# A change to a kernel

A Trainium2 kernel in raw Bass. Each change is traced through the code before it is run; then its result is given, and at the end why.

## The inputs

From the reference program:

~~~python
D_MODEL = 1024
BATCH = 1
SEQ = 1024
DEPTH = 1
RWKV_HEADS = 8
RWKV_HEAD_DIM = 64
RWKV_WIDTH = RWKV_HEADS * RWKV_HEAD_DIM
DECAY_LORA = 64
AAA_LORA = 64
GATE_LORA = 128
RWKV_COLS = 3 * RWKV_WIDTH + DECAY_LORA + AAA_LORA + GATE_LORA
GN_EPS = 64e-5
CONV_WIDTH = 512
CONV_GROUPS = 8
CONV_K = 31
CONV_COLS = 2 * CONV_WIDTH
GATE_COLS = 2 * D_MODEL
IN_COLS = RWKV_COLS + CONV_COLS + GATE_COLS
LN_EPS = 1e-5
RMS_EPS = 1e-6
PEER_HEADS = 8
N_KEYS = 128
N_EXPERTS = N_KEYS * N_KEYS
PEER_QDIM = 128
PEER_HALF = PEER_QDIM // 2
PEER_TOPK = 16
PEER_CHUNK = 128
PLE_DIM = 256
kernel_name = 'hybrid_rwkv7_conformer_peer'
_drawn_inputs = setup_inputs
def setup_inputs(seed: int = 0) -> dict:
    key = jax.random.key(seed)
    ks = jax.random.split(key, 32)
    L, D = DEPTH, D_MODEL
    n = lambda k, shape, scale: jax.random.normal(k, shape, jnp.float32) * scale
    gain = lambda k, shape: 1.0 + 0.05 * jax.random.normal(k, shape, jnp.float32)
    return {
        'x': n(ks[0], (BATCH, SEQ, D), 1.0),
        'p': n(ks[1], (DEPTH, BATCH, SEQ, PLE_DIM), 1.0),
        'norm_mix_g': gain(ks[2], (L, D)),
        'w_in': n(ks[3], (L, D, IN_COLS), D ** -0.5),
        'rwkv_mu': jax.random.uniform(ks[4], (L, RWKV_COLS), jnp.float32),
        'rwkv_w0': jax.random.uniform(ks[5], (L, RWKV_WIDTH), jnp.float32, -6.0, 0.0),
        'rwkv_w_up': n(ks[6], (L, DECAY_LORA, RWKV_WIDTH), 0.1),
        'rwkv_a0': n(ks[7], (L, RWKV_WIDTH), 0.5),
        'rwkv_a_up': n(ks[8], (L, AAA_LORA, RWKV_WIDTH), 0.5 * AAA_LORA ** -0.5),
        'rwkv_g_up': n(ks[9], (L, GATE_LORA, RWKV_WIDTH), GATE_LORA ** -0.5),
        'rwkv_k_k': 0.85 + n(ks[10], (L, RWKV_WIDTH), 0.05),
        'rwkv_k_a': gain(ks[11], (L, RWKV_WIDTH)),
        'rwkv_r_k': n(ks[12], (L, RWKV_HEADS, RWKV_HEAD_DIM), 0.1),
        'rwkv_lnx_g': gain(ks[13], (L, RWKV_WIDTH)),
        'rwkv_lnx_b': n(ks[14], (L, RWKV_WIDTH), 0.01),
        'rwkv_w_o': n(ks[15], (L, RWKV_WIDTH, D), RWKV_WIDTH ** -0.5),
        'conv_dw_w': n(ks[16], (L, CONV_K, CONV_WIDTH), CONV_K ** -0.5),
        'conv_dw_b': n(ks[17], (L, CONV_WIDTH), 0.01),
        'conv_ln_g': gain(ks[18], (L, CONV_WIDTH)),
        'conv_ln_b': n(ks[19], (L, CONV_WIDTH), 0.01),
        'conv_w_o': n(ks[20], (L, CONV_WIDTH, D), CONV_WIDTH ** -0.5),
        'w_out': n(ks[21], (L, D, D), D ** -0.5),
        'norm_ffn_g': gain(ks[22], (L, D)),
        'peer_w_q': n(ks[23], (L, D, PEER_HEADS * PEER_QDIM), D ** -0.5),
        'peer_sub_keys': n(ks[24], (L, PEER_HEADS, 2, N_KEYS, PEER_HALF), PEER_HALF ** -0.5),
        'peer_u': n(ks[25], (L, N_EXPERTS, D), D ** -0.5),
        'peer_v': n(ks[26], (L, N_EXPERTS, D), 0.5),
        'ple_w_proj': n(ks[27], (L, PLE_DIM, D), PLE_DIM ** -0.5),
        'ple_norm_g': gain(ks[28], (L, D)),
        'ple_w_gate': n(ks[29], (L, D, D), D ** -0.5),
        'final_norm_g': gain(ks[30], (D,)),
    }
def setup_inputs(seed=0):
    import zlib
    import numpy as np
    out = dict(_drawn_inputs(seed))
    spreads = {}
    factors = {'rwkv_lnx_b': 4.638, 'conv_dw_b': 3.223, 'conv_ln_b': 4.412, 'ple_norm_g': 6.457}
    for name, (base, spread) in spreads.items():
        noise = np.random.default_rng([zlib.crc32(name.encode()), seed]).standard_normal(out[name].shape)
        drawn = base * np.exp(spread * noise) if base else spread * noise
        out[name] = __import__('jax').numpy.asarray(drawn.astype(out[name].dtype))
    for name, factor in factors.items():
        out[name] = (out[name] * factor).astype(out[name].dtype)
    return out
~~~

## The kernel

This version passes the check below. Parts that the changes do not touch are left out, as marked.

~~~python
from contextlib import ExitStack, contextmanager
import numpy as np
import concourse.bass as bass
from concourse import mybir
F32 = mybir.dt.float32
U32 = mybir.dt.uint32
ALU = mybir.AluOpType
ACT = mybir.ActivationFunctionType
AX = mybir.AxisListType
P = 128
D = 1024
T = 1024
KT = D // P
NT = T // P
HALF = 512
# ... lines 16 to 18 left out
PAIRS = RW // P
# ... lines 20 to 25 left out
GATE_TILES = 2 * D // P
# ... lines 27 to 38 left out
COL, _n = {}, 0
for _name, _rows in VECS:
    COL[_name] = _n
# ... lines 42 to 52 left out
def col(tile, i):
    return tile[:, ds(i, 1)]
# ... lines 55 to 57 left out
    def sem(name):
        taken.append(nc.alloc_semaphore(name))
        return taken[-1]
# ... lines 61 to 64 left out
    def __init__(self, eng, sem, turn=0, each=0, start=0):
        self.eng, self.sem, self.turn, self.each, self.start, self.k = eng, sem, turn, each, start, 0
# ... lines 67 to 72 left out
    def wait(self, k=None):
# ... lines 74 to 79 left out
UW, VW, LW, RINGS = 4, 5, 4, 12
TOGETHER, LAST_TOGETHER = 1, 4
KS = TOPK // 2
SLOTS = NSEL
# ... lines 84 to 91 left out
MIX_AT = 66
# ... lines 93 to 97 left out
AHEAD_T, BEHIND_T, LATE_T = 2 * P, 2 * P, 4 * P
BLOCKS = ((AHEAD_T, BEHIND_T), (AHEAD_T + BEHIND_T, LATE_T))
BLOCK_COLS = [slice(first - AHEAD_T, first - AHEAD_T + size) for first, size in BLOCKS]
W_Q_PARTS = (slice(5, KT), slice(0, 2), slice(2, 5))
COL_TILES = RWKV_TILES + 2 * CONV_TILES + GATE_TILES
# ... lines 103 to 108 left out
AHEAD_COLS = sum(IN_GAPS.values()) // GATE_STEPS
GATE_T = P + BEHIND_T
# ... lines 111 to 114 left out
CHUNKS = 2
LOW, HIGH = slice(0, P // 2), slice(P // 2, P)
SUM_ROWS = [((slice(0, P), slice(0, P)),), ((LOW, HIGH), (HIGH, LOW))]
SUMS = [sum(len(r) for r in SUM_ROWS[:h]) for h in range(NH + 1)]
TAIL_AT, TAIL_SPAN, EARLY_TAILS = 4, 20, NT - 1 - LAG
def token_at(k):
# ... lines 121 to 146 stand in the diff
def head_slot(h):
# ... lines 148 to 171 left out
def column(m):
    if m < 2:
        return 3 * PAIRS + m
    if m < RWKV_TILES:
        return m - 2
    if m < RWKV_TILES + 2 * CONV_TILES:
        i, is_input = divmod(m - RWKV_TILES, 2)
        return RWKV_TILES + i + (0 if is_input else CONV_TILES)
    first = RWKV_TILES + 2 * CONV_TILES
    return first + (m - first + KT) % GATE_TILES
def kind(m):
    if m < RWKV_TILES:
        return "z"
    if m < RWKV_TILES + 2 * CONV_TILES:
        return "conv" if (m - RWKV_TILES) % 2 else "conv gate"
    return "gate"
def outputs_until(m):
    return sum(kind(i) in ("z", "conv") for i in range(m))
# ... lines 190 to 196 left out
def stores_until(m):
    return m - sum(kind(i) == "conv gate" for i in range(m))
def behind_tile(i):
# ... lines 200 to 205 stand in the diff
        return 0
# ... lines 207 to 210 left out
def behind_products(s):
    done, total = (sum(behind_weight(i) for i in range(n)) for n in (s, SLOTS))
    first = AHEAD_COLS * GATE_STEPS
    n = len(BEHIND_STEPS) - first
    return range(first + n * done // total, first + n * (done + behind_weight(s)) // total)
def late_room(s):
    if HEAVY[0] <= s < FILLED[0] or FILLED[1] <= s < MIX_AT + 32 or MIX_AT + 38 <= s < MIX_AT + 48:
# ... lines 218 to 224 stand in the diff
        n = min(room, KT - i % KT)
        at_[g] = range(i, i + n)
# ... lines 227 to 234 left out
def late_done(t, s, behind=0):
    return [i // KT for i in LATE.get(t * SLOTS + s - behind, range(0)) if i % KT == KT - 1]
def late_chunks_done(t, s):
    return [2 * i // KT for i in LATE.get(t * SLOTS + s, range(0)) if i % (KT // 2) == KT // 2 - 1]
def product_slot(k):
    return MIX_AT + 8 + k // 2 if k < KT else MIX_AT + 15 + (k - KT) // 2
# ... lines 241 to 249 stand in the diff
        return [s]
    steps = [BEHIND_STEPS[a] for a in behind_products(s)]
    return [i for i, j in steps if j == (GATE_STEPS if kind(behind_tile(i)) == "gate" else KT) - 1]
# ... lines 253 to 261 left out
def trunk(nc, io, dram):
    with ExitStack() as ctx:
        def buf(name, shape, dt=F32):
            return ctx.enter_context(nc.sbuf_tensor(name, shape, dt))
        sem = ctx.enter_context(semaphores(nc))
# ... lines 267 to 269 left out
        vec, cw, pc = buf("e_vec", [P, NVEC]), buf("e_cw", [P, TAPS * CONV_TILES]), buf("e_pc", [P, PAIRS, NC])
        wa_up, g_up = buf("e_wa_up", [P, RW]), buf("e_g_up", [P, RW])
        w_out, w_q = buf("e_w_out", [P, KT, D]), buf("e_w_q", [P, KT, D])
        w_ple, w_proj = w_out, w_q[:, 0:PLE // P, :]
        keys = buf("e_keys", [P, PH, NKEY])
        g_fin = w_q[:, PLE // P, :]
# ... lines 276 to 279 left out
        def part(at_, n, pattern=None, **sizes):
# ... lines 281 to 288 left out
        ring = [flat_zb[:, i * PAIRS * P:(i + 1) * PAIRS * P].rearrange("p (i t) -> p i t", i=PAIRS) for i in range(6)]
# ... lines 290 to 298 left out
        actT, qT = buf("e_actT", [P, KT, P]), buf("e_qT", [P, PH, P])
# ... lines 300 to 313 stand in the diff
        ahead = flat_q[:, 0:KT * AHEAD_T].rearrange("p (k t) -> p k t", k=KT)
        behind = v[:, 1:3, :].rearrange("p a d -> p (a d)").rearrange("p (k t) -> p k t", k=KT)
        late = late_x[:, :, :].rearrange("p a d -> p (a d)").rearrange("p (k t) -> p k t", k=KT)
# ... lines 317 to 323 left out
            return flat_q[:, taken - n:taken]
# ... lines 325 to 335 stand in the diff
        b_sum = a_rstd[:, AHEAD_T:]
        first_gates = [gt, a_rstd]
# ... lines 338 to 341 left out
        st = buf("e_stats", [P, 8])
# ... lines 343 to 358 left out
        pd = psum("e_pd", [P, D])
        acc = psum("e_acc", [P, D])
        ps, pl = psum("e_ps", [P, HALF]), psum("e_pl", [P, LATE_T])
        c = psum("e_c", [P, D])
# ... lines 363 to 384 stand in the diff
        s_rp, s_ra, s_rv = sem("e_rec_step_in_psum"), sem("e_rec_copied"), sem("e_rec_combined")
        s_gin, s_ring = sem("e_mixer_gate_in"), [sem(f"e_mixer_weights_in{i}") for i in range(RINGS)]
        s_wu, s_cg = sem("e_mixer_weights_used"), sem("e_conv_gated")
        s_mean, s_cen, s_ysq = sem("e_y_mean"), sem("e_y_centred"), sem("e_y_squared")
        s_yvar, s_yvinv, s_yrstd = sem("e_y_variance"), sem("e_y_variance_inverted"), sem("e_y_rstd")
        s_ys, s_y = sem("e_y_step"), sem("e_y_ready")
# ... lines 391 to 397 stand in the diff
        s_qps, s_qT, s_sc = sem("e_q_in_psum"), sem("e_qT_ready"), sem("e_scores_in_psum")
        s_head, s_topk = sem("e_head_copied"), sem("e_head_used")
        s_k, s_idx = sem("e_topk_step"), sem("e_indices_ready")
# ... lines 401 to 407 stand in the diff
        s_hhin, s_hh, s_h2 = sem("e_tile_h_in"), sem("e_tile_summed"), sem("e_tile_sum_out")
# ... lines 409 to 413 left out
# ... lines 414 to 438 stand in the diff
                stored(n, RWKV_TILES)
                sp.dma_start(zin, dram["z"][n]).then_inc(s_zin, 16)
            def conv_load(n):
# ... lines 442 to 458 stand in the diff
                if k == RINGS - 1:
# ... lines 460 to 465 stand in the diff
                    sp.wait_ge(s_ctr, n)
# ... lines 467 to 478 stand in the diff
                sp.wait_ge(s_ctr, after)
# ... lines 480 to 493 stand in the diff
                    sp.dma_start(xt, dram["h2"][m]).then_inc(s_tin, 16)
                if m < NT - 1:
                    p_load(m)
            def p_load(m):
# ... lines 498 to 501 left out
                sp.dma_start(pt, io["pT"][m]).then_inc(s_ptin, 16)
            def out_store(m):
# ... lines 504 to 513 stand in the diff
# ... lines 514 to 547 left out
            def block_store(b, m, src, s_stored):
                first, size = BLOCKS[b]
                n = slice(first // P, (first + size) // P)
                if kind(m) == "z":
                    sp.dma_start(dram["z"][n, :, column(m), :].rearrange("n p t -> p n t"), src.rearrange("p (n t) -> p n t", t=P))\
                        .then_inc(s_stored, 16)
                elif kind(m) == "conv":
                    sp.dma_start(dram["hconv"][column(m) - RWKV_TILES, :, PADT + first:PADT + first + size], src).then_inc(s_stored, 16)
                else:
                    if b == 0:
                        n = slice(first // P - 1, (first + size) // P)
                    sp.dma_start(dram["gates"][n, :, column(m) - RWKV_TILES - 2 * CONV_TILES, :].rearrange("n p t -> p n t"),
                                 src.rearrange("p (n t) -> p n t", t=P)).then_inc(s_stored, 16)
            def behind_store(i):
                m, o = behind_tile(i), behind_stores_until(i)
                if kind(m) == "z":
# ... lines 564 to 576 stand in the diff
            for m in range(UW):
                ahead_w(m)
            for x, (first, size) in zip((behind, late), BLOCKS):
# ... lines 580 to 613 left out
            for t in range(NT + LAG + 1):
                for s in range(SLOTS):
                    if t == 0:
# ... lines 617 to 621 left out
                        if s == SLOTS - 1:
# ... lines 623 to 628 stand in the diff
                    for m in late_done(t, s, 2):
                        if kind(m) != "conv gate":
# ... lines 631 to 635 left out
                    if t + 1 < NT:
# ... lines 637 to 646 stand in the diff
# ... lines 647 to 654 left out
        def _(pool):
# ... lines 656 to 695 left out
# ... lines 696 to 707 stand in the diff
                    pool.wait_ge(s_bm, COL_TILES)
            def gather_u(n, j):
# ... lines 710 to 723 stand in the diff
                for s in range(SLOTS):
                    if v_at(t, s):
# ... lines 726 to 732 stand in the diff
        def _(pe):
# ... lines 734 to 834 left out
            def product(lhs, w, kt, h, out):
                for k in range(kt):
                    last = pe.matmul(out[:, h * HALF:(h + 1) * HALF], lhs[:, k, :], w[:, k, h * HALF:(h + 1) * HALF],
# ... lines 838 to 847 stand in the diff
# ... lines 848 to 963 left out
            def tail_turned(m):
# ... lines 965 to 968 left out
                if m:
# ... lines 970 to 976 stand in the diff
# ... lines 977 to 1066 left out
            def behind_product(a):
# ... lines 1068 to 1075 stand in the diff
                        pe.wait_ge(s_bf[i % 2], i // 2)
                    else:
                        pe.wait_ge(s_af[i % 2], COL_TILES // 2)
# ... lines 1079 to 1086 left out
                if j == (GATE_STEPS if gate else KT) - 1:
                    last.then_inc(s_bm, 1)
            def late_product(i):
                m, k = divmod(i, KT)
# ... lines 1091 to 1096 stand in the diff
                if in_half == KT // 2 - 1:
                    last.then_inc(s_lu, 1)
# ... lines 1099 to 1151 left out
        def _(act):
# ... lines 1153 to 1245 left out
            def ahead_out(m):
# ... lines 1247 to 1253 left out
                if kind(m) == "conv gate":
                    if m > RWKV_TILES:
                        act.wait_ge(s_af[1], m // 2)
                    act.activation(a_cg, src, ACT.Sigmoid).then_inc(s_af[m % 2], 1)
                if kind(m) == "gate":
                    g = m - RWKV_TILES - 2 * CONV_TILES
# ... lines 1260 to 1273 stand in the diff
                    act.wait_ge(s_asum, KT)
                if k >= 3:
                    act.wait_ge(s_bsum, k - 2)
                into = a_sq[k % 2] if k else b_sum
# ... lines 1278 to 1321 stand in the diff
            def y_root(n):
                act.wait_ge(s_yvinv, n + 1)
                act.activation(yrstd, yrstd, ACT.Sqrt).then_inc(s_yrstd, 1)
# ... lines 1325 to 1448 left out
                            if kind(behind_tile(i)) != "conv":
# ... lines 1450 to 1474 left out
        def _(dve):
# ... lines 1476 to 1633 left out
            def block_variance():
                dve.wait_ge(s_bsum, KT)
                view = b_sum
                for b, cols in enumerate(BLOCK_COLS):
# ... lines 1638 to 1667 stand in the diff
# ... lines 1668 to 1720 left out
            def front_rstd(n):
                at_ = rstd_at(n)
                if n >= 2:
# ... lines 1724 to 1730 stand in the diff
# ... lines 1731 to 1903 left out
                dve.scalar_tensor_tensor(out=ahead[:, k, :], in0=ahead[:, k, :], scalar=col(vec, COL["mix_g"] + k),
                                         in1=a_rstd[:, 0:AHEAD_T], op0=ALU.mult, op1=ALU.mult).then_inc(s_aT, 1)
            dve.tensor_scalar(omm[:, :], vec[:, COL["mu"]:COL["mu"] + RWKV_TILES], -1.0, 1.0, ALU.mult, ALU.add).then_inc(s_aT, 1)
# ... lines 1907 to 1922 left out
            for t in range(NT + LAG + 1):
                if t < NT:
                    dve.wait_ge(s_c, t + 1)
                for s in range(SLOTS):
# ... lines 1927 to 1948 left out
                    if t == 0 and s:
# ... lines 1950 to 1955 stand in the diff
# ... lines 1956 to 1959 left out
def program(nc, io, out):
    dram = {"z": nc.dram_tensor("shifted_projection", (NT, P, RWKV_TILES, P), F32).ap(),
            "hconv": nc.dram_tensor("conv_input", (CONV_TILES, P, PADT + T), F32).ap(),
            "gates": nc.dram_tensor("mixer_gates", (NT, P, GATE_TILES, P), F32).ap(),
            "h": nc.dram_tensor("h_after_mixer", (NT, P, D), F32).ap(),
            "h2": nc.dram_tensor("h_after_experts", (NT, P, D), F32).ap(),
            "out": out}
    trunk(nc, io, dram)
VEC_INPUTS = dict(mu="rwkv_mu", w0="rwkv_w0", a0="rwkv_a0", k_k="rwkv_k_k", k_a="rwkv_k_a", r_k="rwkv_r_k",
# ... lines 1969 to 1977 left out
    vec = np.concatenate([a[VEC_INPUTS[name]][0].reshape(-1, P) for name, _ in VECS]).T
# ... lines 1979 to 1987 left out
        "w_c": column_tiles(a["conv_w_o"][0]),
        "w_out": row_tiles(a["w_out"][0]),
        "w_q": row_tiles(a["peer_w_q"][0]),
        "w_ple": row_tiles(a["ple_w_gate"][0]),
        "w_proj": row_tiles(a["ple_w_proj"][0]),
# ... lines 1993 to 2003 left out
    arrays, io = {}, {}
# ... lines 2005 to 2007 left out
        io[name] = nc.dram_tensor(f"in_{name}", a.shape, mybir.dt.from_np(a.dtype), kind="ExternalInput").ap()
# ... lines 2009 to 2012 left out
~~~

## The check

Each version is built for the chip and then run in the instruction-level simulator with its race detector on. The run must end, and the outputs must be finite and agree with the reference within bounds. A version can fail by a data race, a semaphore race, a deadlock, NaN or inf, wrong values, a read of memory that it has not written, or a refusal by the build. The simulator fills memory that was never written with NaN and refuses most reads of bytes that still belong to an earlier tile. The race detector takes semaphore waits and drains, with what follows from them, as order. Queue order serves between TensorE's matmuls and transposes, except in the row-tile case below; on another engine it does not order a compute instruction's write after an earlier compute instruction's read, whatever the distance. It also counts as data races, when nothing orders them, two engines on one PSUM bank and 32-partition quadrant, reads included; two matmuls from different row tiles of one tiling mode into one bank and quadrant; and two Pool instructions in which different Q7 cores both read or both write the same 16 partitions, the cores being counted from each operand's start partition. A wait on an engine's compute instruction covers its earlier compute instructions. Most reads of SBUF or PSUM bytes last written under another tensor's name are refused, padding included.

## Change 1, to the kernel above

~~~diff
--- before.py
+++ after.py
@@ -121,26 +121,54 @@
     return (P // LANES) * (k % LANES) + k // LANES
 def strip_of(lane, h):
     return lane ^ (2 * h)
-MORE_AT = 3 * SLOTS + 64
+ROWS = UW + VW + LW + 2
+KEPT_FROM, LAST_AT = 4, 6 * SLOTS + MIX_AT + 30
+KEPT_RING = (0, 1, 2, 3, 4, 5, 9, 10)
+MORE_AT, PARK_AT = 3 * SLOTS + 64, SLOTS - 12
 U_FIRST, V_FIRST = list(range(UW)), list(range(UW, UW + VW - 1))
+V_MORE = V_FIRST + [UW + VW - 1]
 U_LATER = U_FIRST + [UW + VW, UW + VW + 1]
-V_LATER = V_FIRST + [UW + VW - 1, UW + VW + 2, UW + VW + 3]
+V_LATER = V_MORE + [UW + VW + 2, UW + VW + 3]
+LATE_ROWS = list(range(UW + VW, UW + VW + LW))
+GATE_ROW, X_ROW = ROWS - 2, ROWS - 1
+GATES_AT, X_AT = MIX_AT, MIX_AT + 18
+LENT = {GATE_ROW: [(1, SLOTS, SLOTS + GATES_AT - 12), (2, SLOTS + MIX_AT + 40, 2 * SLOTS + GATES_AT - 12),
+                   *((t, (t - 1) * SLOTS + MIX_AT + 40, t * SLOTS + GATES_AT - 12) for t in range(3, NT - 1))],
+        X_ROW: [(1, SLOTS, SLOTS + X_AT - 12), *((t, t * SLOTS + 26, t * SLOTS + X_AT - 12) for t in range(2, NT - 1))]}
+LENT_TO = {GATE_ROW: "v", X_ROW: "v"}
+def lent_now(g, kind):
+    return [i for i in LENT if LENT_TO[i] == kind and any(first <= g < end for _, first, end in LENT[i])]
 def gather_rows():
-    free_from, turns, held = [-1] * (UW + VW + LW), [0] * (UW + VW + LW), [None] * (UW + VW + LW)
-    u_rows, v_rows = [], []
+    free_from, turns, held = [-1] * ROWS, [0] * ROWS, [None] * ROWS
+    u_rows, v_rows, last_use = [], [], {}
     def take(g, among, kind, m, rows):
         i = min(among, key=lambda b: free_from[b])
         turns[i] += 1
         rows.append((i, turns[i], held[i]))
         free_from[i], held[i] = g, (kind, m)
+        for period, first, end in LENT.get(i, ()):
+            if first <= g < end:
+                last_use[i, period] = (kind, m)
     for g in range(NT * SLOTS + V_LAG):
+        for i in LENT:
+            for period, first, _ in LENT[i]:
+                if g == first:
+                    held[i] = ("lent", period)
         if g >= V_LAG:
-            among = V_FIRST if g < MORE_AT else V_LATER if g < NT * SLOTS else V_LATER + U_LATER
+            more = V_FIRST if g < MORE_AT else V_MORE
+            among = more + lent_now(g, "v") if g < LAST_AT else V_LATER if g < NT * SLOTS else V_LATER + U_LATER
             take(g, among, "v", g - V_LAG, v_rows)
+        if g == LAST_AT:
+            for i in LATE_ROWS:
+                held[i] = ("mixed", NT - 1)
+        if g == PARK_AT:
+            parked_after = max(held[i][1] for i in LATE_ROWS) + 1
+            for i in LATE_ROWS:
+                held[i] = None
         if g < NT * SLOTS:
-            take(g, U_FIRST if g < MORE_AT else U_LATER, "u", g, u_rows)
-    return u_rows, v_rows
-U_ROWS, V_ROWS = gather_rows()
+            take(g, U_FIRST + LATE_ROWS if g < PARK_AT else U_FIRST + lent_now(g, "u") if g < LAST_AT else U_LATER, "u", g, u_rows)
+    return u_rows, v_rows, parked_after, last_use
+U_ROWS, V_ROWS, PARKED_AFTER, LAST_USE = gather_rows()
 def v_at(t, s):
     q = t * SLOTS + s - V_LAG
     return divmod(q, NSEL) if 0 <= q < NT * NSEL else None
@@ -200,6 +228,9 @@
     return (i + FIRST_GATE) % COL_TILES
 def behind_stores_until(i):
     return i - sum(kind(behind_tile(j)) == "conv gate" for j in range(i))
+OUTS = 4
+def stored_of(outs, r):
+    return (outs - r + OUTS - 1) // OUTS
 BEHIND_STEPS = [(i, j) for i in range(COL_TILES) for j in range(GATE_STEPS if kind(behind_tile(i)) == "gate" else KT)]
 def behind_weight(s):
     if not BEHIND_AT <= s < BEHIND_END:
@@ -218,7 +249,7 @@
         return 0
     return 2 if 10 <= s < REC_AT or s >= MIX_AT + 48 else 1
 def late_slots():
-    at_, g, i = {}, SLOTS + 2, 0
+    at_, g, i = {}, SLOTS + KT + 3, 0
     first = g
     while i < COL_TILES * KT:
         room = late_room(g % SLOTS) if g >= first else 0
@@ -241,9 +272,14 @@
 def ring_slot(n, k):
     return MIX_AT if k < RINGS else product_slot(k - RINGS)
 def ring_turn(n, k):
-    i = k % RINGS
-    return i, n * (2 if i < 2 * KT - RINGS else 1) + k // RINGS + 1
+    def uses(n):
+        return [j % RINGS for j in range(2 * KT)] if n < KEPT_FROM else list(KEPT_RING)
+    j = k if n < KEPT_FROM else k - KT
+    i = uses(n)[j]
+    return i, sum(uses(m).count(i) for m in range(n)) + uses(n)[:j + 1].count(i)
 def ring_loads_at(n, s):
+    if n >= KEPT_FROM:
+        return list(range(KT, 2 * KT)) if s == MIX_AT else []
     return [k for k in range(2 * KT) if s == ring_slot(n, k)]
 def behind_done(s):
     if s < AHEAD_COLS:
@@ -300,14 +336,16 @@
         mixt = actT
         p_kk, p_nrm = actT[:, 0:PAIRS, :], actT[:, PAIRS:, :]
         csq, cmean, crstd = actT[:, 0:CONV_TILES, :], actT[:, CONV_TILES, :], actT[:, CONV_TILES + 1, :]
-        xin, gt = buf("e_x", [P, D]), buf("e_gt", [P, D])
-        hh = xin
+        x_room, gt = buf("e_x", [P, D + 2]), buf("e_gt", [P, D])
+        xin = x_room[:, 0:D]
+        hh = x_room
         side = buf("e_side", [P, D + 2])
         xt = side[:, 0:D]
         pt = gbc[:, 0, 0:PLE // P, :]
         u = [buf(f"e_u{i}", [P, D]) for i in range(UW)]
         v, late_x = buf("e_v", [P, VW, D]), buf("e_late", [P, LW, D])
-        rows_in = [u[i][:, :] for i in range(UW)] + [v[:, i, :] for i in range(VW)] + [late_x[:, i, :] for i in range(LW)]
+        rows_in = [u[i][:, :] for i in range(UW)] + [v[:, i, :] for i in range(VW)] + [late_x[:, i, :] for i in range(LW)] + [gt[:, :], xin]
+        kept = [late_x[:, m // 2, m % 2 * HALF:(m % 2 + 1) * HALF].rearrange("p (i t) -> p i t", i=PAIRS) for m in range(KT)]
         a_rstd = v[:, 0, :]
         wd = [buf(f"e_wd{i}", [P, QUARTER * WROW]) for i in range(2)]
         flat_q = w_q[:, :, :].rearrange("p k d -> p (k d)")
@@ -325,11 +363,9 @@
         a_zp = [scratch(AHEAD_T + 8)[:, 0:AHEAD_T + 1] for i in range(2)]
         a_dz, a_cg = scratch(AHEAD_T), scratch(AHEAD_T)
         a_zo = [scratch(AHEAD_T) for i in range(2)]
-        b_zs = [side[:, i * 513:i * 513 + BEHIND_T + 1] for i in range(2)]
-        b_zo = [side[:, i * 513 + BEHIND_T + 1:i * 513 + 2 * BEHIND_T + 1] for i in range(2)]
-        b_gate = [side[:, i * 513:i * 513 + GATE_T] for i in range(2)]
+        b_rooms = [side[:, 0:513], side[:, 513:], x_room[:, 0:513], x_room[:, 513:], wd[0][:, 0:513], wd[1][:, 0:513]]
         x_second = [wd[k // (KT // 2)][:, k % (KT // 2) * P:(k % (KT // 2) + 1) * P] for k in range(KT)]
-        l_zs, l_zo = side[:, 0:LATE_T + 1], side[:, LATE_T + 1:2 * LATE_T + 1]
+        l_out = [side[:, i * 513:i * 513 + LATE_T] for i in range(2)]
         omm = buf("e_omm", [P, RWKV_TILES])
         z_last, z_last_b = buf("e_z_last", [P, RWKV_TILES]), buf("e_z_last_b", [P, RWKV_TILES])
         a_sq = [xin, gt]
@@ -363,22 +399,21 @@
         pi = pd[:, :].rearrange("p (b t) -> p b t", b=2)
         score_px, idx_px, coef_px = ps[:, 0:2 * NKEY].rearrange("p (e k) -> p e k", e=2), ps[:, 2 * NKEY:2 * NKEY + P], ps[:, 3 * NKEY:3 * NKEY + P]
         s_const, s_iota = sem("e_constants"), sem("e_iota_then_spread_buffers_made")
-        s_w_q, s_w_tail = [sem(f"e_query_weights_in{i}") for i in range(len(W_Q_PARTS))], sem("e_tail_weights_in")
+        s_w_q = [sem(f"e_query_weights_in{i}") for i in range(len(W_Q_PARTS))]
         s_ident, s_vec, s_up, s_x = sem("e_identity_made"), sem("e_vectors_in"), sem("e_up_weights_in"), [sem(f"e_xT_pair_in{i}") for i in range(KT // 2)]
-        s_asq, s_asum, s_avar, s_arstd = sem("a_x_squared"), sem("a_squares_summed"), sem("a_variance_inverted"), sem("a_rstd_ready")
+        s_asq, s_asum, s_avar, s_arstd = sem("a_x_squared"), sem("a_squares_summed"), sem("a_then_b_variance_inverted"), sem("a_rstd_then_b_rstd_ready_then_second_tile_kept")
         s_adve, s_aT, s_bT = sem("a_vector_step"), sem("a_first_tokens_normed"), sem("b_tokens_normed")
         s_bx, s_bsq, s_bsum = sem("b_xT_in"), sem("b_x_squared"), sem("b_squares_summed")
-        s_bdve, s_bvar, s_brstd = sem("b_vector_step"), sem("b_variance_inverted"), sem("b_rstd_ready")
+        s_bdve = sem("b_vector_step")
         s_lw, s_lu = [sem(f"l_w_in{i}") for i in range(CHUNKS)], sem("l_w_chunk_used")
-        s_lf, s_lo, s_lst = sem("l_psum_free"), sem("l_z_ready"), sem("l_output_stored")
+        s_lf, s_lo, s_lst = sem("l_output_ready"), sem("l_z_scaled"), [sem(f"l_output_stored{i}") for i in range(2)]
         s_aw, s_am = [sem(f"a_w_in{i}") for i in range(UW)], sem("a_column_tile_in_psum")
         s_af, s_adz = [sem(f"a_psum_pair_free{i}") for i in range(2)], sem("a_z_difference")
         s_ao, s_ast = sem("a_output_ready"), [sem(f"a_output_stored{i}") for i in range(2)]
-        s_second = sem("a_second_tile_kept")
         s_zlast = sem("a_last_column_kept")
         s_bw, s_bm = [sem(f"b_w_in{i}") for i in range(BW)], sem("b_column_tile_in_psum")
         s_bf = [sem(f"b_psum_free{i}") for i in range(2)]
-        s_bo, s_bst = sem("b_output_ready"), [sem(f"b_output_stored{i}") for i in range(2)]
+        s_bo, s_bst = sem("b_output_ready"), [sem(f"b_output_stored{i}") for i in range(OUTS)]
         s_zin, s_hc = sem("e_rec_inputs_in"), sem("e_conv_inputs_in")
         s_pp, s_pa, s_pv = sem("e_prep_in_psum"), sem("e_prep_scalar_step"), sem("e_prep_vector_step")
         s_tap, s_cs, s_cv, s_ca = sem("e_conv_tap"), sem("e_conv_sum"), sem("e_conv_normed"), sem("e_conv_scalar_step")
@@ -391,7 +426,7 @@
         s_yg, s_mix = sem("e_y_gated"), sem("e_mixed")
         s_xin = sem("e_x_in")
         s_hps, s_h, s_hout = sem("e_h_in_psum"), sem("e_h_ready"), sem("e_h_out")
-        s_w_out, s_keys = sem("e_out_weights_in"), sem("e_keys_in")
+        s_w_out, s_keys = sem("e_out_weights_then_kept_conv_weights_then_tail_weights_in"), sem("e_keys_in")
         s_fv, s_var, s_rstd = sem("e_h_mean_square"), sem("e_h_variance"), sem("e_h_rstd")
         s_sq = sem("e_h_squared")
         s_ctr, s_cT = sem("e_c_turned"), sem("e_cT_ready")
@@ -401,7 +436,7 @@
         s_sub, s_exp, s_gates = sem("e_score_less_max"), sem("e_exp"), sem("e_gates_step")
         s_fidx, s_itr, s_idxT = sem("e_indices_as_floats"), sem("e_indices_turned"), sem("e_token_indices_ready")
         s_c = sem("e_tile_switched")
-        s_row = [sem(f"e_rows_in{i}") for i in range(UW + VW + LW)]
+        s_row = [sem(f"e_rows_in{i}") for i in range(ROWS)]
         s_dot, s_gelu, s_coef = sem("e_dot"), sem("e_gelu"), sem("e_coef")
         s_cotr, s_coT, s_wd = sem("e_coef_turned"), sem("e_coefT_ready"), sem("e_weights_spread")
         s_vmm = sem("e_v_added")
@@ -414,25 +449,32 @@
         s_out, s_outd = sem("e_out_ready"), sem("e_out_stored")
         block = ctx.enter_context(nc.Block())
         rows2 = (slice(0, HD), slice(HD, P))
+        def b_room(o):
+            return b_rooms[o % OUTS + (2 if o >= GATE_TILES and o % OUTS >= 2 else 0)]
+        def b_zs(o):
+            return b_room(o)[:, 0:BEHIND_T + 1]
+        def b_zo(o):
+            return b_room(o)[:, BEHIND_T + 1:2 * BEHIND_T + 1]
         def rstd_at(n):
             return 7 if n % 2 else 1
         def tail_parts(m):
             return [slice(0, HALF), slice(HALF, D)] if m == NT - 1 else [slice(0, D)]
         def tail_h(m):
-            return hh[:, :] if m == NT - 1 else xt
+            return xin if m == NT - 1 else xt
         @block.sync
         def _(sp):
             def stored(n, m):
                 b = block_of(n)
                 if b == 1:
-                    sp.wait_ge(s_lst, 16 * stores_until(m))
+                    for i in range(2):
+                        sp.wait_ge(s_lst[i], 16 * stores_until(m) // 2)
                 elif b is None and m <= FIRST_GATE:
                     for i in range(2):
                         sp.wait_ge(s_ast[i], 16 * outputs_until(m) // 2)
                 else:
                     outs = m - FIRST_GATE if m > FIRST_GATE else behind_stores_until(m + GATE_TILES)
-                    for i in range(2):
-                        sp.wait_ge(s_bst[i], 16 * outs // 2)
+                    for r in range(OUTS):
+                        sp.wait_ge(s_bst[r], 16 * stored_of(outs, r))
             def rec_load(n):
                 sp.wait_ge(s_y, n)
                 sp.wait_ge(s_wu, 2 * KT * (n - 1) + 9)
@@ -442,17 +484,22 @@
                 sp.wait_ge(s_tap, n * TAPS * CONV_TILES)
                 stored(n, RWKV_TILES + 2 * CONV_TILES)
                 sp.dma_start(hc[:, :, :], dram["hconv"][:, :, n * P:n * P + PADT + P].rearrange("i p t -> p i t")).then_inc(s_hc, 16)
+            def given_back(i, period):
+                if (i, period) in LAST_USE:
+                    kind_, m = LAST_USE[i, period]
+                    sp.wait_ge({"u": s_dot, "v": s_vmm}[kind_], m + 1)
             def gate_load(n, which):
                 if which:
                     sp.wait_ge(s_cg, n + 1)
                 else:
                     sp.wait_ge(s_sq, n)
+                    given_back(GATE_ROW, n - 1)
                 stored(n, RWKV_TILES + 2 * CONV_TILES + (1 + which) * KT)
                 sp.dma_start(gt[:, :].rearrange("p (k t) -> p k t", t=P),
                              dram["gates"][n, :, (1 - which) * KT:(2 - which) * KT, :]).then_inc(s_gin, 16)
             def ring_load(n, which, m):
                 k = which * KT + m
-                if k >= RINGS:
+                if k >= RINGS and n < KEPT_FROM:
                     sp.wait_ge(s_wu, 2 * KT * n + k - RINGS + 1)
                 else:
                     sp.wait_ge(s_rp, REC_PE * 2 * (n + 1))
@@ -460,6 +507,10 @@
                     sp.wait_ge(s_rv, REC_DVE * 2 * (n + 1))
                 i = ring_turn(n, k)[0]
                 sp.dma_start(ring[i][:, :, :], io[("w_c", "w_r")[which]][m]).then_inc(s_ring[i], 16)
+            def kept_load():
+                sp.wait_ge(s_lu, CHUNKS * COL_TILES)
+                for m in range(KT):
+                    sp.dma_start(kept[m][:, :, :], io["w_c"][m]).then_inc(s_w_out, 16)
             def x_load(n):
                 if n:
                     sp.wait_ge(s_sq, n)
@@ -467,12 +518,16 @@
                     sp.wait_ge(s_hout, 16 * n)
                 else:
                     sp.wait_ge(s_bsum, KT - 1)
+                if n == 1:
+                    stored(0 + 1, COL_TILES)
                 if n >= 3:
                     sp.wait_ge(s_h2, 16 * (n - 2))
-                sp.dma_start(xin[:, :], io["x"][n]).then_inc(s_xin, 16)
+                if n:
+                    given_back(X_ROW, n - 1)
+                sp.dma_start(xin, io["x"][n]).then_inc(s_xin, 16)
             def h_store(n):
                 sp.wait_ge(s_h, 2 * (n + 1))
-                sp.dma_start(dram["h"][n], xin[:, :]).then_inc(s_hout, 16)
+                sp.dma_start(dram["h"][n], xin).then_inc(s_hout, 16)
             def sum_load(n):
                 after = min(n + 3, NT)
                 sp.wait_ge(s_hout, 16 * after)
@@ -480,14 +535,15 @@
                 sp.wait_ge(s_sq, after)
                 if n:
                     sp.wait_ge(s_h2, 16 * n)
-                sp.dma_start(hh[:, :], dram["h"][n]).then_inc(s_hhin, 16)
+                sp.dma_start(xin, dram["h"][n]).then_inc(s_hhin, 16)
             def sum_store(n):
                 sp.wait_ge(s_hh, SUMS[NH] * (n + 1))
-                sp.dma_start(dram["h2"][n], hh[:, :]).then_inc(s_h2, 16)
+                sp.dma_start(dram["h2"][n], xin).then_inc(s_h2, 16)
             def tail_loads(m):
                 if m < NT - 1:
                     if m == 0:
-                        sp.wait_ge(s_lst, 16 * stores_until(COL_TILES))
+                        for i in range(2):
+                            sp.wait_ge(s_lst[i], 16 * stores_until(COL_TILES) // 2)
                     else:
                         sp.wait_ge(s_out, m)
                     sp.wait_ge(s_h2, 16 * (m + 1))
@@ -504,10 +560,13 @@
                 sp.wait_ge(s_out, m + 1)
                 sp.dma_start(dram["out"][m], gt[:, :]).then_inc(s_outd, 16)
             def front(n, s):
-                if s == (30 if n else 2):
+                lent = n >= 2
+                if s == (X_AT if lent else MIX_AT if n == 1 else 30 if n else 2):
                     x_load(n)
-                if n and s == 30:
+                if n and s == (GATES_AT if lent else 30):
                     gate_load(n, 0)
+                if n == KEPT_FROM and s == MIX_AT:
+                    kept_load()
                 for k in ring_loads_at(n, s):
                     ring_load(n, k // KT, k % KT)
                 if n and s == MIX_AT + 13:
@@ -564,13 +623,15 @@
                     sp.wait_ge(s_bo, m + 1)
                 else:
                     sp.wait_ge(s_bf[i % 2], i // 2 + 1)
-                block_store(0, m, b_gate[o % 2] if kind(m) == "gate" else b_zo[o % 2], s_bst[o % 2])
+                block_store(0, m, b_room(o)[:, 0:GATE_T] if kind(m) == "gate" else b_zo(o), s_bst[o % OUTS])
             def late_store(m):
-                if kind(m) == "z":
-                    sp.wait_ge(s_lo, m + 1)
-                else:
-                    sp.wait_ge(s_lf, m + 1)
-                block_store(1, m, l_zo, s_lst)
+                sp.wait_ge(s_lf, m + 1)
+                o = stores_until(m)
+                block_store(1, m, l_out[o % 2], s_lst[o % 2])
+            def late_load():
+                sp.wait_ge(s_dot, PARKED_AFTER)
+                first, size = BLOCKS[1]
+                sp.dma_start(late, io["xT"][:, :, first:first + size].rearrange("k p t -> p k t")).then_inc(s_bx, 16)
             for k in range(KT):
                 sp.dma_start(ahead[:, k, :], io["xT"][k][:, 0:AHEAD_T]).then_inc(s_x[k // 2], 16)
             sp.dma_start(vec[:, :], io["vec"]).then_inc(s_vec, 16)
@@ -623,6 +684,8 @@
                             behind_store(COL_TILES - 1)
                             for q in range(CHUNKS):
                                 late_w(q)
+                        if s == SLOTS - 2:
+                            late_load()
                     for q in late_chunks_done(t, s):
                         if q + CHUNKS < CHUNKS * COL_TILES:
                             late_w(q + CHUNKS)
@@ -637,10 +700,10 @@
                         front(t + 1, s)
                     if t == NT - 2 and s == SLOTS - 1:
                         sp.wait_ge(s_hps, 2 * NT)
-                        sp.dma_start(w_ple[:, :, :], io["w_ple"]).then_inc(s_w_tail, 16)
+                        sp.dma_start(w_ple[:, :, :], io["w_ple"]).then_inc(s_w_out, 16)
                         sp.wait_ge(s_qps, 2 * NT)
-                        sp.dma_start(w_proj, io["w_proj"]).then_inc(s_w_tail, 16)
-                        sp.dma_start(g_fin, io["g_fin"].to_broadcast([P, D])).then_inc(s_w_tail, 16)
+                        sp.dma_start(w_proj, io["w_proj"]).then_inc(s_w_out, 16)
+                        sp.dma_start(g_fin, io["g_fin"].to_broadcast([P, D])).then_inc(s_w_out, 16)
                     if tail_step(t, s):
                         m, k = tail_step(t, s)
                         if k == 0:
@@ -696,12 +759,26 @@
             step(pool.iota(ioti[:, :], [[1, TOPK]], base=0, channel_multiplier=0))
             pool.tensor_copy(iot[:, :], ioti[:, :]).then_inc(s_iota, 1)
             def spread_buffers_made():
-                pool.wait_ge(s_bm, GATE_TILES)
+                for r in range(OUTS):
+                    pool.wait_ge(s_bst[r], 16 * stored_of(stores_until(COL_TILES), r))
                 for i in range(2):
                     pool.memset(wd[i][:, :], 0.0).then_inc(s_iota, 1)
-            def row_free(i, held):
-                if held:
+            def row_free(i, held, first):
+                if held and held[0] == "mixed":
+                    pool.wait_ge(s_wu, (2 * held[1] + 1) * KT)
+                elif held and held[0] == "lent" and i == GATE_ROW:
+                    pool.wait_ge(s_sq, held[1] + 1)
+                elif held and held[0] == "lent":
+                    if held[1] == 1:
+                        pool.wait_ge(s_hout, 16 * 2)
+                        pool.wait_ge(s_ctr, 2)
+                        pool.wait_ge(s_sq, 2)
+                    else:
+                        pool.wait_ge(s_h2, 16 * (held[1] - 1))
+                elif held:
                     pool.wait_ge({"u": s_dot, "v": s_vmm}[held[0]], held[1] + 1)
+                elif first and i in LATE_ROWS:
+                    pool.wait_ge(s_bsq, len(BLOCKS) * KT)
                 elif i >= UW + VW - 1:
                     pool.wait_ge(s_lu, CHUNKS * COL_TILES)
                 elif i >= UW:
@@ -710,14 +787,14 @@
                 i, turn, held = U_ROWS[n * NSEL + j]
                 if j % TOPK == 0:
                     pool.wait_ge(s_idx, n * PH + j // TOPK + 1)
-                row_free(i, held)
+                row_free(i, held, turn == 1)
                 pool.indirect_dma_start(out=rows_in[i], out_offset=None, in_=io["u_tab"],
                                         in_offset=bass.IndirectOffsetOnAxis(ap=idx[n % 2][:, j:j + 1], axis=0)).then_inc(s_row[i], 16)
             def gather_v(n, j):
                 (i, turn, held), k = V_ROWS[n * NSEL + j], token_at(j)
                 if j == 0:
                     pool.wait_ge(s_idxT, n + 1)
-                row_free(i, held)
+                row_free(i, held, turn == 1)
                 pool.indirect_dma_start(out=rows_in[i], out_offset=None, in_=io["v_tab"],
                                         in_offset=bass.IndirectOffsetOnAxis(ap=idxT[n % (LAG + 1)][:, k:k + 1], axis=0)).then_inc(s_row[i], 16)
             for t in range(NT + LAG + 1):
@@ -726,7 +803,7 @@
                         gather_v(*v_at(t, s))
                     if t < NT:
                         gather_u(t, s)
-                    if t == 0 and s == SLOTS - 8:
+                    if t == 1 and s == 4:
                         spread_buffers_made()
         CONSTANTS = 1 + 2 + 1 + 3 + 2 + 1 + 5 + 2 * 10 + 1
         @block.tensor
@@ -838,10 +915,15 @@
                                      start=(k == 0), stop=(k == kt - 1))
                 return last
             def mixer_product(n, which, m, x):
-                at_, turn = ring_turn(n, which * KT + m)
-                pe.wait_ge(s_ring[at_], 16 * turn)
+                if which == 0 and n >= KEPT_FROM:
+                    pe.wait_ge(s_w_out, 16 * (1 + KT))
+                    w = kept[m]
+                else:
+                    at_, turn = ring_turn(n, which * KT + m)
+                    pe.wait_ge(s_ring[at_], 16 * turn)
+                    w = ring[at_]
                 for i in range(PAIRS):
-                    last = pe.matmul(pd[:, m * P:(m + 1) * P], ring[at_][:, i, :], x[:, i, :],
+                    last = pe.matmul(pd[:, m * P:(m + 1) * P], w[:, i, :], x[:, i, :],
                                      start=(i == 0), stop=(i == PAIRS - 1))
                 last.then_inc(s_wu, 1)
             def prep(n, k):
@@ -970,7 +1052,7 @@
                     pe.wait_ge(s_gp, m)
                 else:
                     pe.wait_ge(s_qT, 2 * NT)
-                    pe.wait_ge(s_w_tail, 16 * 3)
+                    pe.wait_ge(s_w_out, 16 * (1 + KT + 3))
                 turned(tail_h(m), s_ttr)
             def ple_gate(m, part):
                 if part == 0:
@@ -1068,8 +1150,8 @@
                 i, j = BEHIND_STEPS[a]
                 gate = kind(behind_tile(i)) == "gate"
                 if a == 0:
-                    pe.wait_ge(s_bT, len(BLOCKS) * KT)
-                    pe.wait_ge(s_second, 2)
+                    pe.wait_ge(s_bT, KT)
+                    pe.wait_ge(s_arstd, 5)
                 if j == 0:
                     pe.wait_ge(s_bw[i % BW], 16 * (i // BW + 1))
                     if i >= 2:
@@ -1091,6 +1173,8 @@
                 half, in_half = divmod(k, KT // 2)
                 if k == 0 and m:
                     pe.wait_ge(s_lf, m)
+                if i == 0:
+                    pe.wait_ge(s_bT, 2 * KT)
                 if in_half == 0:
                     pe.wait_ge(s_lw[half], 16 * (m + 1))
                 last = pe.matmul(pl[:, :], w_late[:, half, in_half, :], late[:, k, :], start=(k == 0), stop=(k == KT - 1))
@@ -1260,14 +1344,15 @@
                     if g == 0:
                         act.wait_ge(s_bsum, KT)
                     if g == KT:
-                        act.wait_ge(s_bT, len(BLOCKS) * KT)
+                        act.wait_ge(s_bT, KT)
+                        act.wait_ge(s_arstd, 3)
                     act.activation(first_gates[g // KT][:, g % KT * P:(g % KT + 1) * P], src[:, 0:P], ACT.Sigmoid)\
                         .then_inc(s_af[m % 2], 1)
             def second_kept(i):
                 act.wait_ge(s_aT, KT)
                 first = i * KT // 2
                 act.activation(wd[i][:, 0:KT // 2 * P].rearrange("p (k t) -> p k t", t=P), ahead[:, first:first + KT // 2, P:],
-                               ACT.Copy).then_inc(s_second, 1)
+                               ACT.Copy).then_inc(s_arstd, 1)
             def block_square(k):
                 if k == 0:
                     act.wait_ge(s_bx, 16 * len(BLOCKS))
@@ -1278,44 +1363,51 @@
                 for x, cols in zip((behind, late), BLOCK_COLS):
                     act.activation(into[:, cols], x[:, k, :], ACT.Square).then_inc(s_bsq, 1)
             def block_root():
-                act.wait_ge(s_bvar, 1)
-                act.activation(a_rstd[:, AHEAD_T:], a_rstd[:, AHEAD_T:], ACT.Sqrt).then_inc(s_brstd, 1)
+                act.wait_ge(s_avar, 2)
+                act.activation(b_sum[:, BLOCK_COLS[0]], b_sum[:, BLOCK_COLS[0]], ACT.Sqrt).then_inc(s_arstd, 1)
+                act.activation(pl[:, :], b_sum[:, BLOCK_COLS[1]], ACT.Sqrt).then_inc(s_arstd, 1)
             def behind_out(i):
                 act.wait_ge(s_bm, i + 1)
                 m, o, first = behind_tile(i), behind_stores_until(i), i % 2 * HALF
                 src = acc[:, first:first + BEHIND_T]
-                if o >= 2:
-                    act.wait_ge(s_bst[o % 2], 16 * (o // 2))
+                if o >= OUTS:
+                    act.wait_ge(s_bst[o % OUTS], 16 * (o // OUTS))
+                if o == 2:
+                    act.wait_ge(s_hout, 16)
+                    act.wait_ge(s_ctr, 1)
+                    act.wait_ge(s_sq, 1)
                 if kind(m) == "z":
                     if m == 0:
                         act.wait_ge(s_aT, KT + 1)
                         act.wait_ge(s_zlast, RWKV_TILES)
                     mu = col(vec, COL["mu"] + column(m))
-                    act.activation(b_zs[o % 2][:, 0:1], col(z_last, column(m)), ACT.Copy)
-                    act.activation(b_zs[o % 2][:, 1:], src, ACT.Copy, scale=mu)
+                    act.activation(b_zs(o)[:, 0:1], col(z_last, column(m)), ACT.Copy)
+                    act.activation(b_zs(o)[:, 1:], src, ACT.Copy, scale=mu)
                     act.activation(col(z_last_b, column(m)), src[:, BEHIND_T - 1:], ACT.Copy, scale=mu)
-                    act.activation(b_zo[o % 2], src, ACT.Copy, scale=col(omm, column(m))).then_inc(s_bf[i % 2], 1)
+                    act.activation(b_zo(o), src, ACT.Copy, scale=col(omm, column(m))).then_inc(s_bf[i % 2], 1)
                 if kind(m) == "conv gate":
-                    act.activation(b_zs[o % 2][:, 0:BEHIND_T], src, ACT.Sigmoid).then_inc(s_bf[i % 2], 1)
+                    act.activation(b_zs(o)[:, 0:BEHIND_T], src, ACT.Sigmoid).then_inc(s_bf[i % 2], 1)
                 if kind(m) == "gate":
-                    act.activation(b_gate[o % 2], acc[:, first:first + GATE_T], ACT.Sigmoid).then_inc(s_bf[i % 2], 1)
+                    act.activation(b_room(o)[:, 0:GATE_T], acc[:, first:first + GATE_T], ACT.Sigmoid).then_inc(s_bf[i % 2], 1)
             def late_out(m):
                 act.wait_ge(s_lu, CHUNKS * (m + 1))
-                i = stores_until(m)
+                o = stores_until(m)
+                out = l_out[o % 2]
                 if m == 0:
+                    for r in range(OUTS):
+                        act.wait_ge(s_bst[r], 16 * stored_of(stores_until(COL_TILES), r))
                     for e in range(2):
-                        act.wait_ge(s_bst[e], 16 * stores_until(COL_TILES) // 2)
                         act.wait_ge(s_bf[e], COL_TILES // 2)
-                else:
-                    act.wait_ge(s_lst, 16 * i)
+                if kind(m) == "conv gate":
+                    act.wait_ge(s_lst[(o + 1) % 2], 16 * ((o + 1) // 2))
+                    act.activation(l_out[(o + 1) % 2], pl[:, :], ACT.Sigmoid).then_inc(s_lf, 1)
+                elif o >= 2:
+                    act.wait_ge(s_lst[o % 2], 16 * (o // 2))
                 if kind(m) == "z":
-                    act.activation(l_zs[:, 0:1], col(z_last_b, column(m)), ACT.Copy)
-                    act.activation(l_zs[:, 1:], pl[:, :], ACT.Copy, scale=col(vec, COL["mu"] + column(m)))
-                    act.activation(l_zo, pl[:, :], ACT.Copy, scale=col(omm, column(m))).then_inc(s_lf, 1)
-                if kind(m) == "conv gate":
-                    act.activation(l_zs[:, 0:LATE_T], pl[:, :], ACT.Sigmoid).then_inc(s_lf, 1)
+                    act.activation(out[:, 0:1], pl[:, 0:1], ACT.Identity, scale=col(omm, column(m)), bias=col(z_last_b, column(m)))
+                    act.activation(out[:, 1:], pl[:, 1:], ACT.Copy, scale=col(omm, column(m))).then_inc(s_lo, 1)
                 if kind(m) == "gate":
-                    act.activation(l_zo, pl[:, :], ACT.Sigmoid).then_inc(s_lf, 1)
+                    act.activation(out, pl[:, :], ACT.Sigmoid).then_inc(s_lf, 1)
             def y_square(n):
                 act.wait_ge(s_cen, n + 1)
                 act.activation(sq, y[:, :, :].rearrange("p i t -> p (i t)"), ACT.Square).then_inc(s_ysq, 1)
@@ -1638,30 +1730,39 @@
                     dve.tensor_scalar(b_sum[:, cols], pd[:, b * HALF:b * HALF + BLOCKS[b][1]], 1.0 / D, RMS_EPS,
                                       ALU.mult, ALU.add).then_inc(s_bdve, 1)
                 dve.wait_ge(s_bdve, 2)
-                dve.reciprocal(view, view).then_inc(s_bvar, 1)
+                dve.reciprocal(view, view).then_inc(s_avar, 1)
             def block_normed(k):
-                dve.wait_ge(s_brstd, 1)
-                for x, cols in zip((behind, late), BLOCK_COLS):
-                    dve.scalar_tensor_tensor(out=x[:, k, :], in0=x[:, k, :], scalar=col(vec, COL["mix_g"] + k),
-                                             in1=b_sum[:, cols], op0=ALU.mult, op1=ALU.mult).then_inc(s_bT, 1)
+                dve.wait_ge(s_arstd, 2)
+                dve.scalar_tensor_tensor(out=behind[:, k, :], in0=behind[:, k, :], scalar=col(vec, COL["mix_g"] + k),
+                                         in1=b_sum[:, BLOCK_COLS[0]], op0=ALU.mult, op1=ALU.mult).then_inc(s_bT, 1)
+            def late_normed(k):
+                dve.wait_ge(s_arstd, 3)
+                dve.wait_ge(s_bx, 16 * (len(BLOCKS) + 1))
+                dve.scalar_tensor_tensor(out=late[:, k, :], in0=late[:, k, :], scalar=col(vec, COL["mix_g"] + k),
+                                         in1=pl[:, :], op0=ALU.mult, op1=ALU.mult).then_inc(s_bT, 1)
             def behind_out(i):
                 m, o = behind_tile(i), behind_stores_until(i)
                 if kind(m) == "z":
                     dve.wait_ge(s_bf[i % 2], i // 2 + 1)
-                    dve.tensor_tensor(b_zo[o % 2], b_zs[o % 2][:, 0:BEHIND_T], b_zo[o % 2], ALU.add).then_inc(s_bo, 1)
+                    dve.tensor_tensor(b_zo(o), b_zs(o)[:, 0:BEHIND_T], b_zo(o), ALU.add).then_inc(s_bo, 1)
                 else:
                     dve.wait_ge(s_bm, i + 1)
                     dve.wait_ge(s_bf[0], i // 2 + 1)
-                    dve.tensor_tensor(b_zo[o % 2], acc[:, i % 2 * HALF:i % 2 * HALF + BEHIND_T], b_zs[o % 2][:, 0:BEHIND_T], ALU.mult)\
+                    dve.tensor_tensor(b_zo(o), acc[:, i % 2 * HALF:i % 2 * HALF + BEHIND_T], b_zs(o)[:, 0:BEHIND_T], ALU.mult)\
                         .then_inc(s_bf[i % 2], 1)
             def late_out(m):
+                o = stores_until(m)
+                out = l_out[o % 2]
                 if kind(m) == "z":
-                    dve.wait_ge(s_lf, m + 1)
-                    dve.tensor_tensor(l_zo, l_zs[:, 0:LATE_T], l_zo, ALU.add).then_inc(s_lo, 1)
+                    dve.wait_ge(s_lo, m + 1)
+                    dve.scalar_tensor_tensor(out=out[:, 1:], in0=pl[:, 0:LATE_T - 1], scalar=col(vec, COL["mu"] + column(m)),
+                                             in1=out[:, 1:], op0=ALU.mult, op1=ALU.add).then_inc(s_lf, 1)
                 else:
                     dve.wait_ge(s_lu, CHUNKS * (m + 1))
                     dve.wait_ge(s_lf, m)
-                    dve.tensor_tensor(l_zo, pl[:, :], l_zs[:, 0:LATE_T], ALU.mult).then_inc(s_lf, 1)
+                    if o >= 2:
+                        dve.wait_ge(s_lst[o % 2], 16 * (o // 2))
+                    dve.tensor_tensor(out, pl[:, :], l_out[(o + 1) % 2], ALU.mult).then_inc(s_lf, 1)
             def conv_gated(n):
                 dve.wait_ge(s_wu, (2 * n + 1) * KT)
                 if n:
@@ -1724,7 +1825,7 @@
                     dve.wait_ge(s_gelu, n - 1)
                 dve.wait_ge(s_h, 2 * (n + 1))
                 dve.wait_ge(s_mix, n + 1)
-                dve.tensor_tensor_reduce(gt[:, :], xin[:, :], xin[:, :], 1.0, 0.0, ALU.mult, ALU.add, st[:, at_ - 1:at_]).then_inc(s_sq, 1)
+                dve.tensor_tensor_reduce(gt[:, :], xin, xin, 1.0, 0.0, ALU.mult, ALU.add, st[:, at_ - 1:at_]).then_inc(s_sq, 1)
                 variance(at_ - 1, n + 1, s_sq, s_fv, s_var)
             def head(n, h, stage):
                 s = sc
@@ -1950,6 +2051,8 @@
                         for i in behind_done(s - 1):
                             if kind(behind_tile(i)) in ("z", "conv"):
                                 behind_out(i)
+                    if t == 1 and 3 <= s < 3 + KT:
+                        late_normed(s - 3)
                     for m in late_done(t, s, 1):
                         if kind(m) in ("z", "conv"):
                             late_out(m)
~~~

### Trace

1. The hunks in order.
 - Row planning: `ROWS` = 15. `GATE_ROW` 13 is `gt` and `X_ROW` 14 is `xin`, both lent to v gathers. Late rows 9..12 serve u until `PARK_AT`, then return at `LAST_AT`.
 - `OUTS`, `stored_of`: four behind stores in flight.
 - `late_slots` starts at SLOTS+11. `ring_turn`/`ring_loads_at` drop the conv weights from n=4.
 - Buffers: `x_room` [P, D+2], `kept` over `late_x`, `b_rooms`, `l_out`.
 - Semaphores: `s_w_tail`, `s_second`, `s_bvar`, `s_brstd` folded into `s_w_out`, `s_arstd`, `s_avar`; `s_bst` becomes 4, `s_lst` 2.
 - SP: `given_back`, `kept_load`, `late_load`, moved `x_load`/`gate_load`. Pool: `row_free` cases, moved memset. PE: kept weights and new waits. ACT/DVE: `block_root` into `pl`, `late_normed`, a new `late_out`.

2. Late rows in tile 0. Can a u gather overwrite block 1 before its squares? The first turn waits `s_bsq >= len(BLOCKS) * KT` = 16, one count per block per k, so all squares are finished. At SLOTS-2 SP reloads raw x after `s_dot >= PARKED_AFTER`, the highest u index held by those rows plus one. No u gather takes them after `PARK_AT` = 116, so the reload cannot meet a live row. `s_bx` goes 32 to 48, and `late_normed` waits 48.

3. `pl` as the rstd holder. ACT writes it with the second Sqrt, making `s_arstd` 3. DVE reads it at t=1, s=3..10 as `in1`, with `in0` in SBUF: one PSUM tensor input, which is legal by the Trainium skill's PSUM page. The first late product, at slot 11, waits `s_bT >= 2*KT`, that is after the eighth `late_normed`. No same-bank overlap shows. Any other user of `pl` in tile 0 would lie in left-out lines.

4. `s_arstd` counts: a's root 1, block roots 2 and 3, `second_kept` 4 and 5. All increments are by ACT. Does `second_kept` follow `block_root`? The call order is left out; the name `a_rstd_then_b_rstd_ready_then_second_tile_kept` states it. With that order, DVE's waits 2 and 3 and PE's 5 each name one increment. `b_sum` shares `a_rstd`; ACT gate g=KT waits `s_bT` KT and `s_arstd` 3 before overwriting it, covering both readers.

5. Behind rooms. Outputs number 38-4 = 34, so `stored_of(34, r)` is 9, 9, 8, 8. Output o waits 16*(o//4) on its own semaphore; for o=5 that is store 1, for o=33 it is the eight earlier stores of r=1. Rooms 2 and 3 lie in `x_room` for o<16 and in `wd` after. At o=2, `s_hout` 16, `s_ctr` 1 and `s_sq` 1 free tile 0's x. At o=18, `s_bm >= 19` puts every gate matmul reading `x_second` before the write. Pool's memset waits for all 34 stores. Widths 257+256 = 513 fit both halves of 1026.

6. Does `x_load(1)` overwrite a room? `stored(0 + 1, COL_TILES)` has m=38, beyond FIRST_GATE; tile 1 lies in no block, so outs = 16 and four stores per semaphore are awaited. Those are exactly the `x_room` outputs. Can SP block on stores it has not issued? The load now runs at slot 66 of t=0, while the same sixteen stores are already demanded by the second gate load at MIX_AT+13 = 79. Whether the sixteenth is issued before 66 depends on left-out `BEHIND_AT`, weights and `GATE_STEPS`. This stays open as the main deadlock risk.

7. Late outputs. For z, ACT writes column 0 as omm·pl[0] + z_last_b and the rest as omm·pl, then `s_lo`; DVE adds mu·pl[t-1] in place. This is the same formula as before. `s_lo >= m+1` is right because the 14 z tiles come first. PE waits `s_lf >= m`, raised only after DVE has finished with `pl`.
 Conv gate m=14, o=14: it writes `l_out[1]`, waiting 16*7, which includes store 13. DVE then writes `l_out[0]` after seven stores there. The next conv gate has o=15, writes `l_out[0]` and waits for eight stores, so store 14 is done. DVE's earlier gate reads are covered by `s_lf >= m`. At the first final gate tile, PE's `s_lf` wait followed by `s_lu` covers the last DVE read. Totals 34/2 = 17 per semaphore; boundary counts 14, 18, 26 and 34 are even.

8. `kept`. Eight 512-column halves fill the four late rows exactly, PAIRS*P = 512. The load at t=3, slot 66 waits `s_lu` for all 38*2 chunks. SP must have issued every late weight by then; starting nine slots later removes 10 steps by `late_room` (eight of 1, one of 2), and the end depends on left-out slots. Row 8's gather already leans on completion near `MORE_AT` = 3*SLOTS+64. PE waits 16*9 on `s_w_out`. The tail's three loads follow `s_hps` 2*NT, so they cannot supply those counts. At `LAST_AT`, rows wait `s_wu` 15*8 = 120, the last kept product.

9. Rings for n>=4: k=8..15 map to 0..5, 9, 10. Turn for n=4, k=8: ring 0 had two uses in each of four tiles, so turn 9; for ring 9, four uses, turn 5. The write waits `s_rp` for tile n's recurrence, a PE instruction after tile n-1's products in program order, and a wait covers earlier ones. Ring 11, the one that needed `s_rv`, is unused.

10. Lent `gt`. Period 1 waits `s_sq` 2; period 2 begins at SLOTS+106 and waits `s_sq` 3, after tile 2's square into `gt`. `gate_load(n,0)` waits `given_back(GATE_ROW, n-1)`; n=3 names period 2 and n=7 names period 6. Tails use `gt` only after `w_ple` is loaded at the end of t=6, past the last period.

11. Lent `xin`. Period 1 waits `s_hout` 32, `s_ctr` 2 and `s_sq` 2. Period t>=2 waits `s_h2` 16*(t-1): at t=2 the sum of tile 0 is stored, at t=6 the sum of tile 4. `x_load(n)` waits the last `s_vmm` of period n-1. Gathers stop 12 slots before each load, leaving PE room. Late sums at t=7 meet no period.

12. `hh = x_room` is now 1026 wide. The printed stores and tails use `xin`; left-out uses are not shown. SBUF grows by 8 bytes a partition in `e_x`. Semaphores change by +5-4 = +1; the total cannot be formed.

13. Weighing. Every printed reuse has a closing wait. The riskiest new access is ACT and then gathered rows writing `x_room`/`xin`, closed by `act.wait_ge(s_hout, 16)` with its neighbours, by `stored(0 + 1, COL_TILES)`, and by `given_back(X_ROW, n - 1)`. The remaining risks rank as SP deadlock at slot 66, then the unseen ACT order for `s_arstd`. The forecast is a pass.

Verdict before the run: it passes the check (chance of passing: 64 in 100).

### Result

The version failed with a data race.

~~~text
RaceCondition: Single-core race (core 0)
WRITE(e_late) without proper synchronization with prior op READ(e_late) which is PE instruction #7020, but this WRITE is only synchronized with PE instructions through #7016. The current op is SDMA packets on SWDGE queue 0 (qPoolDynamic) engines 0,1,2,3,4,5,6,7,8,9,10,11,12,13,14,15 (#1602 on engine 0).
Prior Instruction I-18334 :  PE Matmult wait:S[e_rows_in11]>=240 out=[dt.float32@e_acc_set:[[1024, 32], [1, 512]]] in=[dt.float32@e_late_set+2048:[[4096, 128], [1, 512]], dt.float32@e_wd1_set+128:[[516, 128], [1, 32]]] start_tensor_calc=False stop_tensor_calc=True tile_size=(128, 32) tile_position=(0, 0) 
Current Instruction I-7632 :  PL DMACopy out=[dt.float32@e_late_set+2048:[[4096, 128], [1, 1024]]] in=[dt.float32@in_v_tab_set:[[1024, 16384], [1, 1024]], dt.uint32@e_idxT1_set+118:[[128, 128], [1, 1]], R[Pool_last_index_7630]] queue=qPoolDynamic mode=Copy oob_is_err=True cce_op=AluOpType.bypass single_packet=False ant_dge_precooked=False  update:S[e_rows_in11]+=16
~~~

## Trying a fix

The current instruction, I-7632, is a v gather into `e_late_set+2048`, row 11. The prior one is a v matmul on that row that waited for `e_rows_in11` 240, turn 15. The 116 u gathers before `PARK_AT` cycle over eight rows, giving row 11 fourteen turns, so turn 15 is its first v gather. At `g == LAST_AT`, `V_LATER` already applies and `take` picks row 11, the oldest. Only afterwards does the new `held[i] = ("mixed", NT - 1)` run, erasing that v holder. Turn 16 therefore waits for `s_wu` 120 instead of `s_vmm`; the PE order through #7016 comes from other waits. Turn 15 inherits `None` and lacks the `s_wu` wait altogether. The marking must precede the v take, which mends both turns; rows 9, 10 and 12 are already taken after it.

~~~diff
--- before.py
+++ after.py
@@ -155,11 +155,11 @@
                 if g == first:
                     held[i] = ("lent", period)
+        if g == LAST_AT:
+            for i in LATE_ROWS:
+                held[i] = ("mixed", NT - 1)
         if g >= V_LAG:
             more = V_FIRST if g < MORE_AT else V_MORE
             among = more + lent_now(g, "v") if g < LAST_AT else V_LATER if g < NT * SLOTS else V_LATER + U_LATER
             take(g, among, "v", g - V_LAG, v_rows)
-        if g == LAST_AT:
-            for i in LATE_ROWS:
-                held[i] = ("mixed", NT - 1)
         if g == PARK_AT:
             parked_after = max(held[i][1] for i in LATE_ROWS) + 1
~~~

Turn 15 of row 11 now waits for `s_wu` 120 and turn 16 for the `s_vmm` count of the token that held it. Row choice, turns and space stay the same. Pool meets the `s_wu` wait one gather earlier, in the slot where row 9's u gather already waits for it, and the products fall in slots 74 to 77, so a new deadlock is unlikely. The main risk is a fault in the tails that this one hid. Chance of passing: 88 in 100.

The patched version passed the check.

The check confirms the reordering as a cure: it restores two missing waits, keeps every part of the change and adds no order beyond them. It does not show separately that turn 15 of row 11 lacked its `s_wu` wait, since no message reported that gather; the printed lines show it. The patched version was not run on a chip. The printed code shows no other place to mend.

## Why change 1 failed

The deciding rule is from the check: a write that follows another engine's read needs a wait that covers that read. Before the change, a row's holder was changed by `take` alone, so the next gather on a row always waited for `s_dot` or `s_vmm` of the holder just before it. The Trainium skill's architecture page calls unsynchronised concurrent access to one memory a real hazard, so a chip could multiply a partly overwritten row.

The trace in hindsight. Step 8 went wrong: "At `LAST_AT`, rows wait `s_wu` 15*8 = 120, the last kept product." It assumed that the "mixed" mark precedes that slot's v take and replaces nothing live.

Step 2's "No u gather takes them after `PARK_AT` = 116" holds only until `LAST_AT`, when `U_LATER` takes rows 9 and 10 again; the reload at SLOTS-2 lies well before that. Step 13's "Every printed reuse has a closing wait" is false because of row 11. The deadlock and `s_arstd` order risks that it ranked did not appear, and the patched version passes with those lines unchanged.

Step 6's "Those are exactly the `x_room` outputs" is false but harmless: by `b_room`, eight of the sixteen, those with `o % OUTS >= 2`, lie in `x_room`. The others lie in `side`, and the wait covers all of them.

To carry over. Where a host-side planner records who last held a buffer, run by hand the exact slot at which ownership changes: check that the mark on a buffer is set before that slot allocates it, and that it erases no holder whose last use the next writer must still wait for and no other wait covers.
